# A change to a kernel

A Trainium2 kernel in Tile. Each change is traced through the code before it is run; then its result is given, and at the end why.

## The inputs

From the reference program:

~~~python
D_MODEL = 1024
BATCH = 1
SEQ = 2048
DEPTH = 1
N_META = 16
BLK = 128
META_BLK = BLK
MLA_HEADS = 6
MLA_Q_RANK = 256
MLA_KV_RANK = 128
MLA_NOPE = 64
MLA_ROPE = 32
MLA_V = 64
ROPE_THETA = 10000.0
DIFF_HEADS = 4
DIFF_QK = 32
DIFF_V = 2 * DIFF_QK
SWA_HEADS = 6
SWA_KV_HEADS = 2
SWA_HD = 64
WINDOW = 128
REL_BUCKETS = 32
REL_MAX_DIST = 128
N_BIAS_HEADS = DIFF_HEADS + SWA_HEADS
D_FF = -(-(8 * D_MODEL) // (3 * 256)) * 256
NEG_INF = -1e30
IN_WIDTHS = (MLA_Q_RANK, MLA_KV_RANK, MLA_ROPE,
             DIFF_HEADS * 2 * DIFF_QK, DIFF_HEADS * 2 * DIFF_QK, DIFF_HEADS * DIFF_V,
             SWA_HEADS * SWA_HD, SWA_KV_HEADS * SWA_HD, SWA_KV_HEADS * SWA_HD)
D_IN = sum(IN_WIDTHS)
IN_OFFSETS = tuple(sum(IN_WIDTHS[:i + 1]) for i in range(len(IN_WIDTHS) - 1))
D_MIX = MLA_HEADS * MLA_V + DIFF_HEADS * DIFF_V + SWA_HEADS * SWA_HD
kernel_name = "hymba_mla_diff_swa_hybrid"
_drawn_inputs = setup_inputs
def setup_inputs(seed: int = 0) -> dict:
    key = jax.random.key(seed)
    ks = jax.random.split(key, 20)
    n = jax.random.normal
    f32 = jnp.float32
    return {
        "x": n(ks[0], (BATCH, SEQ, D_MODEL), f32),
        "meta_tokens": n(ks[1], (N_META, D_MODEL), f32),
        "rel_bias": 0.5 * n(ks[2], (REL_BUCKETS, N_BIAS_HEADS), f32),
        "attn_norm": 1.0 + 0.02 * n(ks[3], (DEPTH, D_MODEL), f32),
        "w_in": n(ks[4], (DEPTH, D_MODEL, D_IN), f32) * D_MODEL ** -0.5,
        "mla_q_norm": 1.0 + 0.02 * n(ks[5], (DEPTH, MLA_Q_RANK), f32),
        "mla_w_qb": n(ks[6], (DEPTH, MLA_Q_RANK, MLA_HEADS * (MLA_NOPE + MLA_ROPE)), f32) * MLA_Q_RANK ** -0.5,
        "mla_kv_norm": 1.0 + 0.02 * n(ks[7], (DEPTH, MLA_KV_RANK), f32),
        "mla_w_kvb": n(ks[8], (DEPTH, MLA_KV_RANK, MLA_HEADS * (MLA_NOPE + MLA_V)), f32) * MLA_KV_RANK ** -0.5,
        "diff_lambda": 0.1 * n(ks[9], (DEPTH, 4, DIFF_QK), f32),
        "diff_subln": 1.0 + 0.02 * n(ks[10], (DEPTH, DIFF_V), f32),
        "swa_sinks": n(ks[11], (DEPTH, SWA_HEADS), f32),
        "w_out": n(ks[12], (DEPTH, D_MIX, D_MODEL), f32) * D_MIX ** -0.5,
        "ffn_norm": 1.0 + 0.02 * n(ks[13], (DEPTH, D_MODEL), f32),
        "w_gate": n(ks[14], (DEPTH, D_MODEL, D_FF), f32) * D_MODEL ** -0.5,
        "w_up": n(ks[15], (DEPTH, D_MODEL, D_FF), f32) * D_MODEL ** -0.5,
        "w_down": n(ks[16], (DEPTH, D_FF, D_MODEL), f32) * D_FF ** -0.5,
        "final_norm": 1.0 + 0.02 * n(ks[17], (D_MODEL,), f32),
    }
def setup_inputs(seed=0):
    import zlib
    import numpy as np
    out = dict(_drawn_inputs(seed))
    spreads = {}
    factors = {'attn_norm': 3.677,
     'mla_q_norm': 8.0,
     'mla_kv_norm': 8.0,
     'diff_lambda': 5.975,
     'diff_subln': 27.655,
     'swa_sinks': 64.0,
     'ffn_norm': 11.41,
     'final_norm': 23.696}
    for name, (base, spread) in spreads.items():
        noise = np.random.default_rng([zlib.crc32(name.encode()), seed]).standard_normal(out[name].shape)
        drawn = base * np.exp(spread * noise) if base else spread * noise
        out[name] = __import__('jax').numpy.asarray(drawn.astype(out[name].dtype))
    for name, factor in factors.items():
        out[name] = (out[name] * factor).astype(out[name].dtype)
    return out
~~~

## The kernel

This version passes the check below. Parts that the changes do not touch are left out, as marked.

~~~python
import math
from contextlib import ExitStack
import numpy as np
import concourse.bass as bass
import concourse.tile as tile
from concourse import mybir
from concourse._compat import with_exitstack
F32 = mybir.dt.float32
F32R = mybir.dt.float32r
BF16 = mybir.dt.bfloat16
AF = mybir.ActivationFunctionType
ALU = mybir.AluOpType
# ... lines 13 to 15 left out
P = 128
# ... lines 17 to 30 left out
LINE = 384
# ... lines 32 to 37 left out
NLINE = 17
# ... lines 39 to 48 left out
K_MLA, K_ROPE, K_SWA, K_DIFF = 0, 6, 7, 9
# ... lines 50 to 53 left out
def constants():
# ... lines 55 to 62 left out
    rope = np.concatenate([c, c, -s, s], -1).astype(np.float32).transpose(1, 0, 2)
# ... lines 64 to 74 left out
    return {"c_ident": ident, "c_fold": fold, "c_rope": np.ascontiguousarray(rope),
# ... lines 76 to 80 left out
        n = -(-w // PW)
        pieces = []
        for j in range(n):
            k = (b // n + (1 if j >= n - b % n else 0)) * P + (0 if c else META)
            pieces.append((c, k))
            c += k
        out.append(pieces)
    return out
@with_exitstack
def trunk(ctx: ExitStack, tc: tile.TileContext, a, out):
    nc = tc.nc
    const = ctx.enter_context(tc.tile_pool(name="const", bufs=1, reuse_waits="tile"))
    dram = ctx.enter_context(tc.tile_pool(name="dram", bufs=1, space=DRAM))
    kd = dram.tile([NK, P, L], F32, name="kd")
    wd = dram.tile([SG, P, NT, 272], F32, name="wd")
    vd = dram.tile([NV, P, (NT + 1) * P], F32, name="vd")
    qd = dram.tile([NQ, P, SEQ], F32, name="qd")
    yd = dram.tile([SEQ, D], F32, name="yd")
    hd = dram.tile([SEQ, D], F32, name="hd")
    nd = [dram.tile([7, P, 4, 512], F32, name=f"nd{c}") for c in range(2)]
    fd = [dram.tile([2, 7, P, 512], F32, name=f"fd{f}") for f in range(NF // 2)]
    l1 = dram.tile([NLINE, LINE], F32, name="l1")
    ld = dram.tile([P, NLINE, LINE], F32, name="ld")
    def mm3(ps, xh, xl, wh, wl, start, stop):
        nc.tensor.matmul(out=ps, lhsT=xh, rhs=wh, start=start, stop=False)
        nc.tensor.matmul(out=ps, lhsT=xh, rhs=wl, start=False, stop=False)
        nc.tensor.matmul(out=ps, lhsT=xl, rhs=wh, start=False, stop=stop)
    def f32(t):
        return t.bitcast(F32)
    gains = const.tile([P, 19], F32, name="gains")
    nc.sync.dma_start(out=gains, in_=a["gains_t"])
    ident = const.tile([P, P], F32, name="ident")
    ident_r = const.tile([P, P], F32R, name="ident_r")
    fold = const.tile([P, 64], F32, name="fold")
    half = const.tile([P, 2], F32, name="half")
    nc.vector.memset(half, -0.5)
    nlam = const.tile([P, 1], F32, name="nlam")
    subg = const.tile([P, 64], F32, name="subg")
    gneg = const.tile([P, 18], F32, name="gneg")
    GA, GF, GQ, GKV = 0, 8, 16, 18
    def rms(ss, rs):
        nc.gpsimd.tensor_scalar(out=ss, in0=ss, scalar1=1.0, scalar2=EPS, op0=ALU.mult, op1=ALU.add)
        nc.gpsimd.tensor_tensor(out=rs, in0=ss, in1=half[:, 0:ss.shape[-1]], op=ALU.pow)
    def skew(dst, row, n, c0, w):
        src = bass.AP(tensor=ld.tensor, offset=ld.offset + row * LINE + 127 + c0, ap=[[NLINE * LINE - 1, P], [LINE, n], [1, w]])
        nc.sync.dma_start(out=dst, in_=src)
    def merge_to(dst, x, y):
        tx, ty = sum(c for c, _ in x) or 1.0, sum(c for c, _ in y) or 1.0
        ix = iy = 0
        ax = ay = 0.0
        while ix < len(x) or iy < len(y):
            if iy >= len(y) or (ix < len(x) and ax / tx <= ay / ty):
                dst.append(x[ix])
                ax += x[ix][0]
                ix += 1
            else:
                dst.append(y[iy])
                ay += y[iy][0]
                iy += 1
    def rows_of(items):
        out, cur = [], []
        for x in items:
            cur.append(x)
            if x[0] == 0.0:
                out.append((sum(c for c, _ in cur), cur))
                cur = []
        return out
    def merge(x, y):
        items = []
        merge_to(items, x, y)
        for _, f in items:
            f()
    def phase_a():
        with ExitStack() as st:
            wps = [st.enter_context(tc.tile_pool(name=f"wp{j}", bufs=1, side="right", reuse_waits="tile")) for j in range(5)]
            wp = wps[4]
            stage = st.enter_context(tc.tile_pool(name="stage", bufs=SB, reuse_waits="tile"))
            io = st.enter_context(tc.tile_pool(name="io", bufs=2, reuse_waits="tile"))
            wk = st.enter_context(tc.tile_pool(name="wk", bufs=1, reuse_waits="tile"))
            sm = st.enter_context(tc.tile_pool(name="sm", bufs=4, reuse_waits="tile"))
            psA = st.enter_context(tc.tile_pool(name="psA", bufs=4, space=PSUM, side="right", reuse_waits="tile"))
            psT = st.enter_context(tc.tile_pool(name="psT", bufs=4, space=PSUM, reuse_waits="tile"))
            x_v = a["x"][0].rearrange("(t p) d -> t p d", p=P)
            rope = {}
            def load_x(t):
                xr = io.tile([P, KD, P], F32, name="xr")
                nc.sync.dma_start(out=xr, in_=a["x_t"][t])
                xt = io.tile([P, D], F32, name="xt", bufs=1)
                if t == 0:
                    nc.gpsimd.memset(xt, 0.0)
                    nc.sync.dma_start(out=xt[0:META], in_=a["meta_tokens"])
                else:
                    nc.sync.dma_start(out=xt, in_=x_v[t - 1])
                if t:
                    load_rope(t)
                return xt, xr
            def load_rope(t):
                rope[t] = sm.tile([P, 64], F32, name="rope")
                nc.sync.dma_start(out=rope[t], in_=a["c_rope"][:, t])
            warm = wk.tile([P, 4, P], F32, name="so", bufs=3)
            nc.vector.memset(warm, 0.0)
            wr = warm.rearrange("p k c -> p (k c)").bitcast(F32R)
            wps_ = psT.tile([P, 512], F32, name="psT")
            for _ in range(12):
                nc.tensor.matmul(out=wps_, lhsT=wr[:, 0:P], rhs=wr, start=True, stop=True)
            def constants_late():
                nc.sync.dma_start(out=ident, in_=a["c_ident"])
                nc.vector.tensor_copy(out=ident_r, in_=ident)
                nc.sync.dma_start(out=fold, in_=a["c_fold"])
                load_rope(0)
            nc.vector.tensor_scalar(out=gneg[:, 0:8], in0=gains[:, 0:8], scalar1=-(32.0 ** -0.5), scalar2=None, op0=ALU.mult)
            nc.vector.tensor_scalar(out=gneg[:, 8:16], in0=gains[:, 0:8], scalar1=-0.125, scalar2=None, op0=ALU.mult)
            nc.vector.tensor_scalar(out=gneg[:, 16:18], in0=gains[:, 16:18], scalar1=-(96.0 ** -0.5), scalar2=None, op0=ALU.mult)
            def load_w(dh, dl, src, nk, segs, gain, after=None):
                off = 0
                for (s0, w), g in zip(segs, gain):
                    o = slice(off, off + w)
                    m = min(nk, 1 << (SW // w).bit_length() - 1)
                    for b in range(0, nk, m):
                        if after and b // m == after[0]:
                            after[1]()
                        raw = stage.tile([P, SW], F32, name="raw")
                        rv = raw[:, 0:m * w].rearrange("p (k c) -> p k c", c=w)
                        nc.sync.dma_start(out=rv, in_=src[b * P:(b + m) * P, s0:s0 + w].rearrange("(k p) c -> p k c", p=P))
                        for k in range(b, b + m):
                            nc.scalar.activation(out=dh[:, k, o], in_=rv[:, k - b], func=AF.Copy, scale=g[:, k:k + 1])
                            nc.vector.scalar_tensor_tensor(out=dl[:, k, o], in0=rv[:, k - b], scalar=g[:, k:k + 1],
                                                           in1=f32(dh[:, k, o]), op0=ALU.mult, op1=ALU.subtract)
                    off += w
            wq_h = wp.tile([P, 2, 576], F32R, name="wq_h")
            wq_l = wp.tile([P, 2, 576], F32R, name="wq_l")
            wkv_h = wp.tile([P, 1, 768], F32R, name="wkv_h")
            wkv_l = wp.tile([P, 1, 768], F32R, name="wkv_l")
            wi = [[wps[j].tile([P, KD, CW[j]], F32R, name=f"wi{j}{e}") for e in range(2)] for j in range(4)]
            ga = gains[:, 0:8]
            first = []
            load_w(*wi[0], a["w_in"][0], KD, C0, (ga,), (1, lambda: first.append(load_x(0))))
            x_next = first[0]
            constants_late()
            load_w(*wi[1], a["w_in"][0], KD, C1, (ga, ga))
            load_w(wkv_h, wkv_l, a["mla_w_kvb"][0], 1, ((0, 384), (384, 384)), (gains[:, 18:19],) * 2)
            def late_weights():
                load_w(*wi[2], a["w_in"][0], KD, C2, (ga, gneg[:, 0:8]))
                load_w(*wi[3], a["w_in"][0], KD, C3, (gneg[:, 8:16],))
                load_w(wq_h, wq_l, a["mla_w_qb"][0], 2, ((0, 288), (288, 288)), (gneg[:, 16:18],) * 2)
            def bias_lines():
                rb = sm.tile([NB + 1, NLINE], F32, name="rb", bufs=1)
                r31 = sm.tile([NB, 10], F32, name="r31", bufs=1)
                nc.vector.memset(rb, 0.0)
                nc.vector.memset(rb[NB:NB + 1], BIG)
                nc.sync.dma_start(out=rb[0:NB, 0:10], in_=a["rel_bias"])
                nc.sync.dma_start(out=r31, in_=a["rel_bias"][NB - 1:NB].to_broadcast([NB, 10]))
                nc.vector.tensor_tensor(out=rb[0:NB, 0:10], in0=r31, in1=rb[0:NB, 0:10], op=ALU.subtract)
                for j in range(2):
                    r0, m, b0 = ((0, 11, 0), (11, 6, 4))[j]
                    hot = stage.tile([P, SW], F32, name="raw")
                    nc.sync.dma_start(out=hot[0:NB + 1, 0:LINE], in_=a["c_hot"][:, j])
                    ps = psT.tile([P, 512], F32, name="psT")
                    nc.tensor.matmul(out=ps[0:m, 0:LINE], lhsT=rb[:, b0:b0 + m], rhs=hot[0:NB + 1, 0:LINE], start=True, stop=True)
                    line = stage.tile([P, SW], F32, name="raw")
                    nc.vector.tensor_copy(out=line[0:m, 0:LINE], in_=ps[0:m, 0:LINE])
                    nc.sync.dma_start(out=l1[r0:r0 + m], in_=line[0:m, 0:LINE])
                    yield
                for b in range(0, P, 16):
                    nc.sync.dma_start(out=ld[b:b + 16].rearrange("p n c -> p (n c)"),
                                      in_=l1.rearrange("(o n) c -> o (n c)", o=1).to_broadcast([16, NLINE * LINE]))
                    yield
            def diff_constants():
                lpq = stage.tile([P, SW], F32, name="raw")
                lp = lpq[:, 0:128].rearrange("p (a d) -> p a d", d=32)
                lq = lpq[:, 128:192].rearrange("p (a d) -> p a d", d=32)
                le = sm.tile([P, 2], F32, name="le", bufs=1)
                nc.sync.dma_start(out=lp, in_=a["diff_lambda"].rearrange("o a d -> o (a d)").to_broadcast([P, 128]).rearrange("p (a d) -> p a d", d=32))
                lv = lp.rearrange("p (a b) d -> p a b d", b=2)
                nc.vector.tensor_tensor(out=lq, in0=lv[:, :, 0], in1=lv[:, :, 1], op=ALU.mult)
                nc.vector.tensor_reduce(out=le, in_=lq, axis=AX.X, op=ALU.add)
                nc.scalar.activation(out=le, in_=le, func=AF.Exp)
                nc.vector.tensor_scalar(out=nlam, in0=le[:, 1:2], scalar1=le[:, 0:1], scalar2=-LAM0, op0=ALU.subtract, op1=ALU.add)
                nc.sync.dma_start(out=subg, in_=a["diff_subln"].to_broadcast([P, 64]))
                nc.vector.tensor_scalar(out=subg, in0=subg, scalar1=1.0 - LAM0, scalar2=None, op0=ALU.mult)
            def project(xh, xl, j):
                ps = psA.tile([P, 512], F32, name="psA")
                for k in range(KD):
                    mm3(ps[:, 0:CW[j]], xh[:, k], xl[:, k], wi[j][0][:, k], wi[j][1][:, k], k == 0, k == KD - 1)
                return ps
            def hilo(h, l, src, scale):
                nc.scalar.activation(out=h, in_=src, func=AF.Copy, scale=scale)
                nc.vector.scalar_tensor_tensor(out=l, in0=src, scalar=scale, in1=f32(h), op0=ALU.mult, op1=ALU.subtract)
            def rotate(dst, src, t, n):
                tb = rope[t]
                cc = tb[:, 0:32].unsqueeze(1).to_broadcast([P, n, 32])
                s1 = tb[:, 32:48].unsqueeze(1).to_broadcast([P, n, 16])
                s2 = tb[:, 48:64].unsqueeze(1).to_broadcast([P, n, 16])
                tmp = wk.tile([P, 6, 32], F32, name="rtmp")
                tm = tmp[:, 0:n]
                nc.gpsimd.tensor_tensor(out=tm[:, :, 0:16], in0=src[:, :, 16:32], in1=s1, op=ALU.mult)
                nc.gpsimd.tensor_tensor(out=tm[:, :, 16:32], in0=src[:, :, 0:16], in1=s2, op=ALU.mult)
                nc.gpsimd.tensor_tensor(out=dst, in0=src, in1=cc, op=ALU.mult)
                nc.gpsimd.tensor_tensor(out=dst, in0=dst, in1=tm, op=ALU.add)
            def split_sb(h, l, src):
                nc.gpsimd.tensor_scalar(out=h, in0=src, scalar1=1.0, scalar2=1.0, op0=ALU.mult, op1=ALU.mult)
                nc.gpsimd.tensor_tensor(out=l, in0=src, in1=f32(h), op=ALU.subtract)
            vv = vd.rearrange("h p (t c) -> t p h c", c=P)
            def split_x(t, xt, xr):
                ss = sm.tile([P, 1], F32, name="ss")
                rs = sm.tile([P, 1], F32, name="rs")
                nc.scalar.activation(out=xt, in_=xt, func=AF.Square, scale=1.0 / 32.0, accum_out=ss)
                rms(ss, rs)
                xh = wk.tile([P, KD, P], F32R, name="xh", bufs=2)
                xl = wk.tile([P, KD, P], F32R, name="xl", bufs=2)
                for b in range(0, KD, 4):
                    nc.scalar.copy(out=xh[:, b:b + 4], in_=xr[:, b:b + 4])
                    nc.vector.tensor_tensor(out=xl[:, b:b + 4], in0=xr[:, b:b + 4], in1=f32(xh[:, b:b + 4]), op=ALU.subtract)
                return xh, xl, rs
            flip = {"n": 0}
            def flush(t, src, b, m):
                meta, i = t == 0, t - 1
                ps = psT.tile([P, 512], F32, name="psT").bitcast(F32R)
                pv = f32(ps.rearrange("p (k c) -> p k c", c=P))
                for j in range(m):
                    nc.tensor.transpose(ps[:, j * P:(j + 1) * P], src[:, j], ident_r)
                so = wk.tile([P, 4, P], F32, name="so", bufs=3)
                flip["n"] += 1
                if flip["n"] % 2 and t < NT:
                    nc.vector.tensor_copy(out=so[:, 0:m], in_=pv[:, 0:m])
                else:
                    nc.scalar.copy(out=so[:, 0:m], in_=pv[:, 0:m])
                cs, w = (slice(0, META), META) if meta else (slice(META + i * P, META + (i + 1) * P), P)
                if b >= NK:
                    common["store"] = nc.sync.dma_start(out=qd[b - NK:b - NK + m, :, i * P:(i + 1) * P].rearrange("k p c -> p k c"), in_=so[:, 0:m]).ins
                elif b != K_ROPE:
                    nc.sync.dma_start(out=kd[b:b + m, :, cs].rearrange("k p c -> p k c"), in_=so[:, 0:m, 0:w])
                else:
                    nc.sync.dma_start(out=kd[b, :, cs], in_=so[:, 0, 0:w])
                    sw = so[:, 1:1 + SG]
                    if meta:
                        mt = wk.tile([P, SG, NT, META], F32, name="so", bufs=3)
                        nc.gpsimd.tensor_scalar(out=mt, in0=sw[:, :, 0:META].unsqueeze(2).to_broadcast([P, SG, NT, META]),
                                                scalar1=1.0, scalar2=1.0, op0=ALU.mult, op1=ALU.mult)
                        for g in range(SG):
                            nc.sync.dma_start(out=wd[g, :, :, 0:META], in_=mt[:, g])
                    else:
                        nc.sync.dma_start(out=wd[:, :, i, 144:272].rearrange("g p c -> p g c"), in_=sw)
                        if i == 0:
                            nc.sync.dma_start(out=wd[:, :, 0, 16:144].rearrange("g p c -> p g c"), in_=sw)
                        if i + 1 < NT:
                            nc.sync.dma_start(out=wd[:, :, i + 1, 16:144].rearrange("g p c -> p g c"), in_=sw)
            def group(name, n):
                return wk.tile([P, n, P], F32R, name=name)
            nxt = split_x(0, *x_next)
            late = []
            lines = bias_lines()
            def drain(k):
                for _ in range(min(k, len(late))):
                    late.pop(0)()
            for t in range(NT + 1):
                meta = t == 0
                xh, xl, rs = nxt
                if t < NT:
                    x_next = load_x(t + 1)
                vs = wk.tile([P, NV, 2, 64], F32R, name="vs")
                s2 = sm.tile([P, 2], F32, name="s2")
                r2 = sm.tile([P, 2], F32, name="r2")
                cc = wk.tile([P, 3, P], F32, name="cc")
                ps = project(xh, xl, 0)
                kk = ps[:, 0:256].rearrange("p (m d) -> p m d", d=32)
                gd = [group(f"gd{j}", 4) for j in range(2)]
                for j in range(2):
                    dst = gd[j].rearrange("p m (s u d) -> p m s u d", s=2, u=2)
                    for u in range(2):
                        hilo(dst[:, :, 0, u], dst[:, :, 1, u], kk[:, 4 * j:4 * j + 4], rs)
                hilo(vs[:, 6:10, 0], vs[:, 6:10, 1], ps[:, 256:512].rearrange("p (h d) -> p h d", d=64), rs)
                drain(3)
                ps = project(xh, xl, 1)
                kr = wk.tile([P, 1, 32], F32, name="kr")
                krr = wk.tile([P, 1, 32], F32, name="krr")
                nc.scalar.activation(out=cc[:, 2], in_=ps[:, 0:128], func=AF.Copy, scale=rs)
                nc.scalar.activation(out=ps[:, 0:128], in_=cc[:, 2], func=AF.Square, scale=128.0 ** -0.5, accum_out=s2[:, 1:2])
                nc.scalar.activation(out=kr[:, 0], in_=ps[:, 128:160], func=AF.Copy, scale=rs)
                gs = group("gs", 3)
                dst = gs[:, 1:3].rearrange("p g (s d) -> p g s d", s=2)
                hilo(dst[:, :, 0], dst[:, :, 1], ps[:, 160:288].rearrange("p (g d) -> p g d", d=64), rs)
                hilo(vs[:, 10:12, 0], vs[:, 10:12, 1], ps[:, 288:416].rearrange("p (g d) -> p g d", d=64), rs)
                rotate(krr, kr, t, 1)
                dst = gs[:, 0].rearrange("p (s u d) -> p s u d", s=2, u=2)
                split_sb(dst[:, 0], dst[:, 1], krr.to_broadcast([P, 2, 32]))
                drain(9)
                flush(t, gd[0], K_DIFF, 4)
                flush(t, gd[1], K_DIFF + 4, 4)
                if t < NT and meta:
                    late_weights()
                    nxt = split_x(t + 1, *x_next)
                if t >= 4:
                    next(lines, None)
                if t == 3:
                    diff_constants()
                if not meta:
                    ps = project(xh, xl, 2)
                    nc.scalar.activation(out=cc[:, 0:2], in_=ps[:, 0:256].rearrange("p (k c) -> p k c", c=P), func=AF.Copy, scale=rs)
                    nc.scalar.activation(out=ps[:, 0:256], in_=cc[:, 0:2].rearrange("p k c -> p (k c)"), func=AF.Square,
                                         scale=1.0 / 16.0, accum_out=s2[:, 0:1])
                    gq = group("gq", 4)
                    dst = gq.rearrange("p m (j s d) -> p (m j) s d", s=2, d=32)
                    hilo(dst[:, :, 0], dst[:, :, 1], ps[:, 256:512].rearrange("p (m d) -> p m d", d=32), rs)
                    flush(t, gs, K_ROPE, 3)
                    if t < NT:
                        nxt = split_x(t + 1, *x_next)
                    ps = project(xh, xl, 3)
                    gw = [group(f"gw{j}", 3) for j in range(2)]
                    for j in range(2):
                        dst = gw[j].rearrange("p h (s d) -> p h s d", s=2)
                        hilo(dst[:, :, 0], dst[:, :, 1], ps[:, 192 * j:192 * j + 192].rearrange("p (h d) -> p h d", d=64), rs)
                    rms(s2, r2)
                    flush(t, gq, NK + Q_DIFF, 4)
                else:
                    late.append(lambda t=t, gs=gs: flush(t, gs, K_ROPE, 3))
                    rms(s2[:, 1:2], r2[:, 1:2])
                lat = {}
                def latents(c0, cc=cc, lat=lat):
                    ch = wk.tile([P, 3, P], F32R, name="ch")
                    cl = wk.tile([P, 3, P], F32R, name="cl")
                    ps = psT.tile([P, 512], F32, name="psT")
                    pv = ps.rearrange("p (k c) -> p k c", c=P)
                    for k in range(c0, 3):
                        nc.tensor.transpose(pv[:, k], cc[:, k], ident)
                    nc.scalar.copy(out=ch[:, c0:3], in_=pv[:, c0:3])
                    nc.vector.tensor_tensor(out=cl[:, c0:3], in0=pv[:, c0:3], in1=f32(ch[:, c0:3]), op=ALU.subtract)
                    lat.update(ch=ch, cl=cl)
                if meta:
                    late.append(lambda f=latents: f(2))
                else:
                    latents(0)
                def mla_kv(b, t=t, lat=lat, vs=vs, r2=r2, gm={}):
                    ch, cl = lat["ch"], lat["cl"]
                    ps = psA.tile([P, 512], F32, name="psA")
                    o = slice(b * 384, (b + 1) * 384)
                    mm3(ps[:, 0:384], ch[:, 2], cl[:, 2], wkv_h[:, 0, o], wkv_l[:, 0, o], True, True)
                    pv = ps[:, 0:384].rearrange("p (h c) -> p h c", c=P)
                    gm[b] = group(f"gm{b}", 3)
                    dst = gm[b].rearrange("p h (s d) -> p h s d", s=2)
                    hilo(dst[:, :, 0], dst[:, :, 1], pv[:, :, 0:64], r2[:, 1:2])
                    hilo(vs[:, 3 * b:3 * b + 3, 0], vs[:, 3 * b:3 * b + 3, 1], pv[:, :, 64:128], r2[:, 1:2])
                    late.append(lambda: flush(t, gm[b], K_MLA + 3 * b, 3))
                    if b == 1:
                        late.append(lambda: nc.sync.dma_start(out=vv[NT if t == 0 else t - 1], in_=f32(vs.rearrange("p h s d -> p h (s d)"))))
                def mla_q(b, t=t, lat=lat, r2=r2, st_={}):
                    ch, cl = lat["ch"], lat["cl"]
                    if b == 0:
                        st_["qr"] = wk.tile([P, 6, 32], F32, name="qr")
                        st_["qrr"] = wk.tile([P, 6, 32], F32, name="qrr")
                    qr, qrr = st_["qr"], st_["qrr"]
                    ps = psA.tile([P, 512], F32, name="psA")
                    o = slice(b * 288, (b + 1) * 288)
                    for k in range(2):
                        mm3(ps[:, 0:288], ch[:, k], cl[:, k], wq_h[:, k, o], wq_l[:, k, o], k == 0, k == 1)
                    pv = ps[:, 0:288].rearrange("p (h c) -> p h c", c=96)
                    gn = group(f"gn{b}", 3)
                    dst = gn.rearrange("p h (s d) -> p h s d", s=2)
                    hilo(dst[:, :, 0], dst[:, :, 1], pv[:, :, 0:64], r2[:, 0:1])
                    nc.scalar.activation(out=qr[:, 3 * b:3 * b + 3], in_=pv[:, :, 64:96], func=AF.Copy, scale=r2[:, 0:1])
                    late.append(lambda: flush(t, gn, NK + Q_MLA + 3 * b, 3))
                    if b == 1:
                        gr = group("gr", 3)
                        rotate(qrr, qr, t, 6)
                        dst = gr.rearrange("p m (j s d) -> p (m j) s d", s=2, d=32)
                        split_sb(dst[:, :, 0], dst[:, :, 1], qrr)
                        late.append(lambda: flush(t, gr, NK + Q_ROPE, 3))
                if not meta:
                    flush(t, gw[0], NK + Q_SWA, 3)
                    flush(t, gw[1], NK + Q_SWA + 3, 3)
                late.append(lambda f=mla_kv: (f(0), f(1)))
                if not meta:
                    late.append(lambda f=mla_q: f(0))
                    late.append(lambda f=mla_q: f(1))
            drain(3)
            drain(9)
    def phase_b(window):
        with ExitStack() as st:
            logits = ExitStack()
# ... lines 460 to 465 left out
            sm = st.enter_context(tc.tile_pool(name="smb", bufs=6, reuse_waits="tile"))
# ... lines 467 to 594 left out
            def early(h, q):
                return ExitStack() if h == 0 and q <= EQ else tc.issue_after(common["store"])
            def fetch(loads, q):
                for t, src, kind in loads:
                    if kind == "k":
                        c = key_cols(q)
                        nc.sync.dma_start(out=f32(t[:, c]), in_=src[:, c])
                    else:
                        v = src.rearrange("p (t c) -> p t c", c=P)
# ... lines 604 to 663 left out
            def diff_units(h):
                loads = [new_k(K_DIFF + 2 * h + m) for m in range(2)] + [new_v(6 + h)]
# ... lines 666 to 673 left out
            def diff_unit(h, g, q, hf, kt, vt):
# ... lines 675 to 677 left out
                def combine():
                    (p0, s0), (p1, s_1) = maps
                    maps.clear()
                    r = sm.tile([P, 2], F32, name="rd")
                    nc.vector.reciprocal(out=r[:, 0:1], in_=s0)
                    nc.vector.reciprocal(out=r[:, 1:2], in_=s_1)
                    cf = sm.tile([P, 1], F32, name="cf")
                    nc.vector.tensor_scalar(out=cf, in0=s0, scalar1=r[:, 1:2], scalar2=nlam, op0=ALU.mult, op1=ALU.mult)
# ... lines 686 to 748 left out
    def phase_o(feed):
        with ExitStack() as st:
            swa = ExitStack()
# ... lines 752 to 855 left out
            early = ExitStack()
# ... lines 857 to 863 left out
            common["wk"] = wk
            top = st.enter_context(ExitStack())
            io = top.enter_context(tc.tile_pool(name="ioo", bufs=NIO - 1, reuse_waits="tile"))
            wy = top.enter_context(tc.tile_pool(name="wyo", bufs=2, reuse_waits="tile"))
            wo = [top.enter_context(ExitStack()) for j in range(2)][::-1]
# ... lines 869 to 886 left out
            def load_out(t):
                ahead[t] = [io.tile([P, D], F32, name=n) for n in ("yt", "xto")]
                for x, src in zip(ahead[t], (y_v[t], x_v[t])):
                    nc.sync.dma_start(out=x, in_=src)
# ... lines 891 to 996 left out
    def phase_f():
        TH, FH = 512, NF // 2
        with ExitStack() as st:
# ... lines 1000 to 1018 left out
            def gate_up():
                with ExitStack() as s2:
                    s1 = ExitStack()
                    pools = {}
                    gk = common["gk"] = st.enter_context(tc.tile_pool(name="gk", bufs=5, side="right", reuse_waits="tile"))
                    xa = s1.enter_context(tc.tile_pool(name="xa", bufs=2, side="right", reuse_waits="tile"))
                    wk = common["wk"]
# ... lines 1026 to 1044 left out
                    def weight(blk, i):
                        x, y, sg = WS[i]
                        src = blk[x]
                        if y is not None:
                            src = gk.tile([P, 4, P], F32, name="wsum", bufs=2)
                            combine(src, blk[x], blk[y], sg)
                        h = gk.tile([P, 4, P], F32R, name="wgh")
                        l = gk.tile([P, 4, P], F32R, name="wgl")
                        nc.scalar.copy(out=h, in_=src)
                        nc.vector.tensor_tensor(out=l, in0=src, in1=f32(h), op=ALU.subtract)
# ... lines 1055 to 1064 left out
                    def product(c, blk, close, after):
                        def mul(i):
                            ps = ahead.pop(i) if i in ahead else times(c, i, weight(blk, i))
# ... lines 1068 to 1112 left out
                    ahead = {i: times(0, i, weight(nxt, i)) for i in XORD[:2]}
# ... lines 1114 to 1118 left out
                    ahead.update({i: times(0, i, weight(nxt, i)) for i in XORD[2:4]})
# ... lines 1120 to 1122 left out
                    hk = s2.enter_context(tc.tile_pool(name="hk", bufs=2, reuse_waits="tile"))
                    gate, hb = {}, {}
                    for n, (c, f, u) in enumerate(steps):
# ... lines 1126 to 1129 left out
                        def give(i):
                            x, y, sg = HS[i]
                            src = hb[x]
                            if y is not None:
                                src = hk.tile([P, TH], F32, name="hs")
                                eng = nc.vector if (c, f) == (1, FH - 1) and i in (0, 6) else nc.gpsimd
                                combine(src, hb[x], hb[y], sg, eng)
                            nc.sync.dma_start(out=fd[f][c, i], in_=src)
# ... lines 1138 to 1159 left out
            def start_down():
                gk = common["gk"]
# ... lines 1162 to 1164 left out
                def split_right(pool, src):
                    h = pool.tile([P, 512], F32R, name="bh")
                    l = pool.tile([P, 512], F32R, name="bl")
                    nc.scalar.copy(out=h, in_=src)
                    nc.vector.tensor_tensor(out=l, in0=src, in1=f32(h), op=ALU.subtract)
# ... lines 1170 to 1174 left out
                def left(c, i, f):
# ... lines 1176 to 1178 left out
                    down["load"] = nc.sync.dma_start(out=f32(l), in_=fd[f][c, i]).ins
# ... lines 1180 to 1186 left out
            def finish_down():
                split_right, load_right, left, wsr, bwa, w0, x0 = (down[k] for k in ("split_right", "load_right", "left", "wsr", "bwa", "w0", "x0"))
                with ExitStack() as s2:
# ... lines 1190 to 1193 left out
                    sm = s2.enter_context(tc.tile_pool(name="smf", bufs=4, reuse_waits="tile"))
# ... lines 1195 to 1205 left out
                    def right(i, f):
                        x, y, sg = DS[i]
                        src = raw(x, f)
                        if y is not None:
                            z = raw(y, f)
                            s = ws.tile([P, 512], F32, name="wsd")
                            combine(s, src, z, sg)
                            src = s
                        n = count["b"] % NBB
                        count["b"] += 1
                        return split_right(bwa if n < NB0 else bw, src)
# ... lines 1217 to 1261 left out
                    for i in DORDER:
                        ws_ = w0 if i == DORDER[0] else {}
                        for c in range(2):
# ... lines 1265 to 1267 left out
                            for f in range(FH):
# ... lines 1269 to 1271 left out
                                if extra and (f >= NAB or (i, c) != (DORDER[0], 0)):
                                    with tc.issue_after(down["load"]):
# ... lines 1274 to 1286 left out
    shared = ExitStack()
    common = {}
# ... lines 1289 to 1318 left out
~~~

## The check

Each version is built for the chip and then run in the instruction-level simulator with its race detector on. The run must end, and the outputs must be finite and agree with the reference within bounds. A version can fail by a data race, a semaphore race, a deadlock, NaN or inf, wrong values, a read of memory that it has not written, or a refusal by the build. The simulator fills memory that was never written with NaN and refuses most reads of bytes that still belong to an earlier tile. Tile gives a tile its slot at its first write; tiles of one tag take their slots in the order in which the code first writes them, while other ready work may be reordered; a deadlock over slots is found when the kernel is built. The race detector takes semaphore waits and drains, with what follows from them, as order. Queue order serves between TensorE's matmuls and transposes, except in the row-tile case below; on another engine it does not order a compute instruction's write after an earlier compute instruction's read, whatever the distance. It also counts as data races, when nothing orders them, two engines on one PSUM bank and 32-partition quadrant, reads included; two matmuls from different row tiles of one tiling mode into one bank and quadrant; and two Pool instructions in which different Q7 cores both read or both write the same 16 partitions, the cores being counted from each operand's start partition. A wait on an engine's compute instruction covers its earlier compute instructions. Most reads of SBUF or PSUM bytes last written under another tensor's name are refused, padding included.

## Change 1, to the kernel above

~~~diff
--- before.py
+++ after.py
@@ -365,8 +365,11 @@
                 dst = gs[:, 0].rearrange("p (s u d) -> p s u d", s=2, u=2)
                 split_sb(dst[:, 0], dst[:, 1], krr.to_broadcast([P, 2, 32]))
                 drain(9)
-                flush(t, gd[0], K_DIFF, 4)
-                flush(t, gd[1], K_DIFF + 4, 4)
+                if meta:
+                    late += [lambda j=j, t=t, gd=gd: flush(t, gd[j], K_DIFF + 4 * j, 4) for j in range(2)]
+                else:
+                    flush(t, gd[0], K_DIFF, 4)
+                    flush(t, gd[1], K_DIFF + 4, 4)
                 if t < NT and meta:
                     late_weights()
                     nxt = split_x(t + 1, *x_next)
~~~

### Trace

1. The diff has one hunk. At t=0 the two `flush` calls on `gd[0]` and `gd[1]` (kd planes K_DIFF to K_DIFF+7) move from inline into `late`. For t>0 they stay inline. Touched are tags gd0/gd1 (wk, bufs=1), psT (4 slots), `so` (3), and the length and order of `late`. No shape or index changes.

2. Do the closures bind correctly? `lambda j=j, t=t, gd=gd` takes j, t and the list as defaults. `late +=` runs in `phase_a` itself, where `late` is local, so `drain` sees the same list. The flush arguments are the old ones, and t=0 still selects columns 0 to META. The binding is sound.

3. Does gd0 with one slot lock up? At t=1 `hilo(dst[:, :, 0, u], ...)` writes the new gd0 before `drain(3)` issues the transposes reading the old one. The new write waits for the release. Those transposes need only the old gd0, `ident_r` and a psT slot, none of which follows from the new gd0. They are on TensorE while the waiting write is on ScalarE, so no cycle forms.

4. How does the queue of `late` run now? End of t=0: [gd0, gd1, gs, latents, kv], five entries instead of three. At t=1 `drain(3)` takes gd0, gd1 and gs; two remain. `drain(9)` evaluates `range(min(k, len(late)))` once, giving 2, and runs latents(0) and mla_kv(0). The latter appends flush gm0, flush gm1 and the vs store, which stay. Before the change they were taken by this same drain(9).

5. Does the later drain of latents(0) lock cc or psA? cc(1) is now written before the code reads cc(0), so it waits for latents(0), whose psT tile follows only the warm-up tile and the three t=0 flushes. psA order at t=1, up to drain(9), is project 0, project 1, kv(0) b=0, kv(0) b=1: exactly four slots. Project 0 is held until vs(1) gets its slot, which needs the kv(0) writes and the vs(0) store. Both kv tiles have slots, and the vs(0) store, issued in code at t=2, needs only vs(0). No cycle closes there.

6. Middle trips. End of t=1: three leftovers plus kv, q0, q1 make 6. At t=2 drain(3) leaves 3, drain(9) runs those 3 (kv1, q0, q1), and these append gm0, gm1, vs, gn0, gn1, gr: 6. End of t=2: 9. At t=3 drain(3) takes gm0, gm1, vs of t=1; drain(9) sees 6 and runs gn0, gn1, gr of t=1 and kv2, q0, q1; 6 are appended. End of t=3: 9 again, and this repeats. Each new gm and gn is written after the old one's flush in code. In psA, kv tiles free once vs gets its slot from the previous store, which is ready by then, so the steady state also moves.

7. Last trip and tail. NT=16, so the loop ends at t=16 with 9 entries: gm0, gm1, vs, gn0, gn1, gr of t=15 and kv, q0, q1 of t=16. The closing `drain(3)` takes the first three. The closing `drain(9)` computes min(9, 6)=6 and runs gn0, gn1, gr of t=15, then kv16, q0, q1. These append six more: flush gm0, gm1, the vs store to `vv[15]`, flush gn0, gn1, gr, all of t=16. No printed line after that drains. With the old length 3, drain(3) ran kv, q0, q1 and drain(9) took all six.

8. What stays unwritten? kd planes 0 to 5, columns 16+15*128 to 16+16*128; qd planes of Q_MLA and Q_ROPE, columns 1920 to 2047; the whole `vd` block 15 for all 12 value heads. Each has only these writers in the printed lines. `fetch` loads `src[:, c]` and the `v` view of `src` for the attention phase. Its ranges are partly left out, but the last query block needs its own keys and values, including vd for diff and SWA heads, so the load reads DRAM bytes never written.

9. Does `common["store"]` still hold? It is now the gr store of t=15, an existing instruction, so `issue_after` builds. It cannot supply the missing stores.

10. Weighing: no lock over gd, cc, vs or psA closes. The certain fault is the six items left in `late`: the last block's MLA keys, MLA queries and all its values are never stored, then read. The simulator's NaN fill makes this show as a read of unwritten memory, with NaN as its neighbouring description. The forecast is a read of never-written DRAM.

Verdict before the run: it reads memory that it has not written, or goes out of bounds (chance of passing: 3 in 100).

### Result

The version produced NaN or inf.

~~~text
NonfiniteError: kd_60 has 16384 nan elements, 25%
~~~

## Trying a fix

Steps 7 and 8 found this. The 16384 NaN elements of `kd_60` are 128 partitions by 128 columns, likely the unstored last block of a 512-column `kd` load, hence 25%. One more closing `drain(9)` must issue all six leftovers, including the `vd` and `qd` stores.

~~~diff
--- before.py
+++ after.py
@@ -457,4 +457,5 @@
                     late.append(lambda f=mla_q: f(1))
             drain(3)
+            drain(9)
             drain(9)
     def phase_b(window):
~~~

The second closing `drain(9)` takes exactly six entries, none of which appends another, so every t=16 store is issued and `common["store"]` is again the last rope-query store. The added flushes need only finished groups, psT and `so` slots, and nothing coded earlier waits for them. The longer lag over `vs` and psA already got through the build. A hidden race is the remaining risk. Chance of passing: 90 in 100.

The patched version passed the check.

The pass confirms that the six entries left after the loop were the fault and that nothing behind them fails the check; the patched version was not run on a chip. The patch cures it, keeps the deferral and leaves the queue longer. A second `drain(9)` at t=1 could restore its old length, untested. The 512-column load is a guess at the left-out `key_cols`. The added flushes also read `ident_r`, in `nc.tensor.transpose(ps[:, j * P:(j + 1) * P], src[:, j], ident_r)`; it is written long before them.

## Why change 1 failed

`drain` fixes its count first, `range(min(k, len(late)))`, so a call never runs what its own entries append. The rule is in the kernel's own list arithmetic. Before the change the last trip ended with three entries: the closing `drain(3)` ran them, and `drain(9)` took the six they appended. A chip would be harmed too: the last block would attend with whatever DRAM held (not run).

The trace in hindsight. The cause was reached; only the way it shows differs. Step 10 expected the checker to report a read of unwritten memory, with NaN as the neighbouring outcome, and the check reported NaN elements.

Step 7 decided it and holds when recounted. Step 8 leaned on left-out lines for what is read; the result bears it out for kd. The missing qd and `vd` stores are not reported separately, but follow from the same six items, and the patched version, which issues them all, passes. That the failing version was built and ran also settles the slot doubts of steps 3 to 6.

To carry over. When a change adds items to a deferred queue whose drain fixes its count before running, and whose items append more, recount the length per trip to the last and check that the closing drains also empty what they themselves append.
